# A change to a kernel

A Trainium2 kernel in Tile. Each change is traced through the code before it is run; then its result is given, and at the end why.

## The inputs

From the reference program:

~~~python
D_MODEL = 1024
BATCH = 1
SEQ = 2048
DEPTH = 1
D_MIX = D_MODEL
A_HEAD_DIM = 64
A_HEADS = (D_MIX // 2) // A_HEAD_DIM
A_WIDTH = A_HEADS * A_HEAD_DIM
DILATED_PATTERNS = ((128, 1), (512, 4), (2048, 16))
BLOCK = 128
B_HEADS = 8
QK_NOPE_DIM = 64
QK_ROPE_DIM = 32
V_HEAD_DIM = (D_MIX - A_WIDTH) // B_HEADS
B_WIDTH = B_HEADS * V_HEAD_DIM
Q_LORA_RANK = 256
KV_LORA_RANK = 128
ROPE_THETA = 10000.0
REL_BUCKETS = 32
REL_MAX_DISTANCE = 2048
EPS = 1e-6
IN_SPLITS = (A_WIDTH, A_WIDTH, A_WIDTH, A_WIDTH,
             Q_LORA_RANK, KV_LORA_RANK, QK_ROPE_DIM, B_WIDTH)
IN_COLS = sum(IN_SPLITS)
kernel_name = "hybrid_dilated_swa_mla_gated"
_drawn_inputs = setup_inputs
def setup_inputs(seed: int = 0) -> dict:
    key = jax.random.key(seed)
    ks = jax.random.split(key, 18)
    f32 = jnp.float32
    def nrm(k, shape, scale):
        return jax.random.normal(k, shape, f32) * scale
    def gain(k, shape):
        return 1.0 + 0.05 * jax.random.normal(k, shape, f32)
    x = jax.random.normal(ks[0], (BATCH, SEQ, D_MODEL), f32)
    offsets = jax.random.randint(ks[1], (BATCH, 1), 0, 1024, dtype=jnp.int32)
    positions = (jnp.arange(SEQ, dtype=jnp.int32)[None, :] + offsets).astype(jnp.int32)
    return {
        "x": x,
        "positions": positions,
        "rel_bias": nrm(ks[2], (REL_BUCKETS, A_HEADS), 0.1),
        "norm_gain": gain(ks[3], (DEPTH, D_MODEL)),
        "w_in": nrm(ks[4], (DEPTH, D_MODEL, IN_COLS), D_MODEL ** -0.5),
        "a_q_gain": gain(ks[5], (DEPTH, A_HEAD_DIM)),
        "a_k_gain": gain(ks[6], (DEPTH, A_HEAD_DIM)),
        "q_c_gain": gain(ks[7], (DEPTH, Q_LORA_RANK)),
        "w_uq": nrm(ks[8], (DEPTH, Q_LORA_RANK, B_HEADS * (QK_NOPE_DIM + QK_ROPE_DIM)), Q_LORA_RANK ** -0.5),
        "kv_c_gain": gain(ks[9], (DEPTH, KV_LORA_RANK)),
        "w_ukv": nrm(ks[10], (DEPTH, KV_LORA_RANK, B_HEADS * (QK_NOPE_DIM + V_HEAD_DIM)), KV_LORA_RANK ** -0.5),
        "qn_gain": gain(ks[11], (DEPTH, QK_NOPE_DIM)),
        "qr_gain": gain(ks[12], (DEPTH, QK_ROPE_DIM)),
        "kn_gain": gain(ks[13], (DEPTH, QK_NOPE_DIM)),
        "kr_gain": gain(ks[14], (DEPTH, QK_ROPE_DIM)),
        "w_out": nrm(ks[15], (DEPTH, D_MIX, D_MODEL), D_MIX ** -0.5),
    }
def setup_inputs(seed=0):
    import zlib
    import numpy as np
    out = dict(_drawn_inputs(seed))
    spreads = {}
    factors = {'rel_bias': 8.0,
     'norm_gain': 8.0,
     'a_q_gain': 8.0,
     'a_k_gain': 8.0,
     'q_c_gain': 8.0,
     'kv_c_gain': 8.0,
     'qn_gain': 8.0,
     'qr_gain': 8.0,
     'kn_gain': 8.0,
     'kr_gain': 8.0}
    for name, (base, spread) in spreads.items():
        noise = np.random.default_rng([zlib.crc32(name.encode()), seed]).standard_normal(out[name].shape)
        drawn = base * np.exp(spread * noise) if base else spread * noise
        out[name] = __import__('jax').numpy.asarray(drawn.astype(out[name].dtype))
    for name, factor in factors.items():
        out[name] = (out[name] * factor).astype(out[name].dtype)
    return out
~~~

## The kernel

This version passes the check below. Parts that the changes do not touch are left out, as marked.

~~~python
from contextlib import ExitStack
import numpy as np
import concourse.bass as bass
import concourse.tile as tile
from concourse import mybir
from concourse._compat import with_exitstack
import concourse._compat as _compat
def _warn_once_fixed(msg, *args, **kwargs):
    kwargs.pop("level", None)
    pass
_compat.warn_once_per_call_stack = _warn_once_fixed
_compat.log.warn_once_per_call_stack = _warn_once_fixed
# ... lines 13 to 57 left out
class Pipe:
    def __init__(self):
        self.live = []
    def add(self, stages):
        self.live.append(list(stages))
# ... lines 63 to 65 left out
        self.live = [u for u in self.live if u]
# ... lines 67 to 82 left out
def hybrid_kernel(ctx: ExitStack, tc: tile.TileContext, x, positions, rel_bias, norm_gain, w_in,
# ... lines 84 to 96 left out
    dr = ctx.enter_context(tc.tile_pool(name="dram", bufs=1, space=DRAM))
# ... lines 98 to 110 left out
    rD = [dr.tile([16, 128], F32, name=f"rD{i}") for i in range(16)]
# ... lines 112 to 145 left out
    def store(dst, src):
        deferred.append((clock[0] + 1, dst, src))
# ... lines 148 to 412 left out
    def unit_qk(key, b, p0, isq):
# ... lines 414 to 426 left out
        def s4():
# ... lines 428 to 433 left out
            if isq:
                act.activation(t[:, :, 0, :], tp[:, 0:2, :], AF.Copy, scale=gAcol)
                ends.append(lambda: dve.scalar_tensor_tensor(
# ... lines 437 to 440 left out
            else:
                act.activation(t[:, :, 0, :], tp[:, 0:2, :], AF.Copy)
                ends.append(lambda: dve.tensor_sub(t[:, :, 1, :], tp[:, 0:2, :], f32(t[:, :, 0, :])))
# ... lines 444 to 558 left out
    for i in range(3):
        misc.append(lambda i=i: (bias_oh(i + 1) if i < 2 else None, bias_mm(i)))
    misc += [idle, idle] + [lambda u=u, i=i: bias_rows(i, u) for u in range(8) for i in (0, 1)]
    misc.append(lambda: bias_rows(2))
# ... lines 563 to 568 left out
    late = []
    for gi, (half, nm) in enumerate(seq):
        key = (half, nm)
        units = []
        if nm[0] == "z":
            zi = int(nm[1])
            for c in (2 * half, 2 * half + 1):
                for j in range(2):
                    units.append(unit_z(key, j, c, 2 * zi + j))
        else:
            for b in range(8 * half, 8 * half + 8):
                if nm == "g0":
                    units.append(unit_g0(key, b))
                elif nm == "g1":
                    units.append(unit_g1(key, b))
                elif nm == "g2":
                    units.append(unit_g2(key, b))
                else:
                    units.append(unit_qk(key, b, 2 * int(nm[1]), nm[0] == "q"))
        nu = len(units)
        for i, unit in enumerate(units):
            if half == 1 and nm[0] == "z" and not (todo_bg or bg.live):
                late.append((gi, i, nu, unit))
# ... lines 592 to 673 left out
    late_n = len(late)
    for n, (gi, i, nu, unit) in enumerate(late):
        def f(n=n, gi=gi, i=i, unit=unit):
            clock[0] += 1
            flush()
            unit[0]()
            if n:
                late[n - 1][3][1]()
            for u in SPLIT4[i]:
                w_split(4 * gi + 4 + u)
        zsteps.append(f)
    zsteps.append(lambda: (late[-1][3][1](), flush(True)))
# ... lines 686 to 696 left out
    HD = [dict() for _ in range(8)]
# ... lines 698 to 885 left out
    def a_trans(h, w, m, u):
        H = HD[h]
        tp = psS.tile([128, 4, 128], F32, name="T", bufs=3)
        if w < 3:
            blocks = [(0, 0), (1, -1), (1, 0), (2, -1), (2, 0), (3, -1), (3, 0)]
            if w == 1 and m:
                blocks.append((0, -1))
# ... lines 893 to 908 left out
    def a_pv(h, w, m, u):
# ... lines 910 to 923 left out
        if u and w == 1 and m:
            todo.append((-1, 3, 1))
# ... lines 926 to 944 left out
    def a_den0(h):
        H = HD[h]
        H["e"] = expand8(H["den"][3], pool), spread(H["den"][2].rearrange("p r n -> p n r")[:, :, None, :].to_broadcast([128, 4, 4, 4]),
                            mid(R32b), "E32", pool)
    def a_den1(h):
        H = HD[h]
        e8, e2 = H["e"]
        c = H["c"] = psS.tile([128, 2, 256], F32, name="S", bufs=3)
        pe.matmul(c[:, 0, 0:16], e8, R8b, start=True, stop=False, skip_group_check=True)
        pe.matmul(c[:, 1, 0:64], L32b, e2, start=False, stop=True, skip_group_check=True)
    def a_den2(h):
        H = HD[h]
        c = H["c"]
        rd = H["rden"] = PA2.tile([128, 16], F32, name="rden", bufs=2)
        pick(rd.rearrange("p (n y) -> p n y", n=4), c[:, 1, 0:64], "p n y r -> p n y r",
             R32[:, None, None, :].to_broadcast([128, 4, 4, 4]))
        dve.tensor_tensor(rd, c[:, 0, 0:16], rd, op=OP.add)
        dve.tensor_tensor(rd, H["den"][1], rd, op=OP.add)
        dve.reciprocal(rd, rd)
    def a_shift(h):
        H = HD[h]
        H["bot"] = PA2.tile([64, S], F32, name="bot", bufs=1)
        sp.dma_start(H["bot"], H["acc"][64:128, :])
        H["g"] = PA2.tile([64, S], F32, name="gA_", bufs=1)
        sp.dma_start(H["g"], GD[h // 2][64 * (h % 2):64 * (h % 2) + 64, :])
    def a_rd0(h):
        tp = psS.tile([128, 4, 128], F32, name="T", bufs=3)
        pe.transpose(tp[0:16, 0, :], HD[h]["rden"], ident)
        rt = HD[h]["rt"] = PA2.tile([16, 128], F32, name="rtA", bufs=1)
        dve.tensor_copy(rt, tp[0:16, 0, :])
    def a_rd1(h, m):
        rb = HD[h]["rb", m] = PA2.tile([64, 512], F32, name="rbA", bufs=2)
        dst = rD[h][4 * m:4 * m + 4, :]
        act.dma_start(rb, bass.AP(tensor=dst.tensor, offset=dst.offset, ap=[[0, 64], [1, 512]]))
    def a_gate(h, m):
        g = HD[h]["g"][:, 512 * m:512 * m + 512]
        dve.tensor_tensor(g, HD[h]["rb", m], g, op=OP.mult)
    def a_sum(h, m):
        s = slice(512 * m, 512 * m + 512)
        o = HD[h]["bot"][:, s]
        pool.tensor_tensor(o, HD[h]["acc"][0:64, s], o, op=OP.add)
    def a_out(h, m):
        s = slice(512 * m, 512 * m + 512)
        o = HD[h]["bot"][:, s]
        pool.tensor_tensor(o, o, HD[h]["g"][:, s], op=OP.mult)
    def a_store(h):
        sp.dma_start(mixD[h], HD[h]["bot"])
    def seq_s(h):
        tiles = [(1, m, u) for m in range(4) for u in range(2)]
# ... lines 994 to 998 left out
        def do(f, f3, t):
            if t[0] == 3:
                f3(h, t[1])
            else:
                f(h, *t)
        for i in range(25):
            def f(i=i):
                if i in (4, 6, 12, 16):
                    q_turn(h, (4, 6, 12, 16).index(i))
                if i < 24:
                    do(s_tile, s_tile3, tiles[i])
                if i:
                    do(s_red, s_red3, tiles[i - 1])
            steps.append(f)
        if 0 < h < 7:
            steps.insert(18, lambda: a_loadq(h + 1))
            steps.insert(LDS, lambda: (a_loadb(h + 1), a_loadk(h + 1, 0), a_loadk(h + 1, 1)))
        for f in (m_fwd0, m_fwd1, m_fwd2, m_back1, m_back2):
            steps.append(lambda f=f: f(h))
            steps.append(idle)
        return steps
    def s_groups(h):
        tiles = [(1, m, u) for m in range(4) for u in range(2)]
        for m in range(4):
            tiles += [(2, m, u) for u in range(2)]
            if m % 2 == 0:
                tiles += [(3, 2 * m + u, None) for u in range(4)]
        out = []
        for g in range(8):
            def tile(i):
                if i in QT:
                    q_turn(h, QT.index(i))
                t = tiles[i]
                if t[0] == 3:
                    s_tile3(h, t[1])
                else:
                    s_tile(h, *t)
            def red(i):
                t = tiles[i]
                if t[0] == 3:
                    s_red3(h, t[1])
                else:
                    s_red(h, *t)
            def end(g=g):
                if g == 1 and h < 7:
                    a_turnb(h + 1)
                if g == 0 and h < 7:
                    a_loadb(h + 1)
                    a_loadk(h + 1, 0)
                    a_loadk(h + 1, 1)
                if g == 5 and h < 7:
                    a_loadq(h + 1)
                if g == 7:
                    m_fwd0(h)
            r = range(3 * g, 3 * g + 3)
            out.append(([lambda i=i: tile(i) for i in r], [lambda i=i: red(i) for i in r], end))
        return out
    UNITS = [((1, m, 0), (1, m, 1)) for m in range(4)] + [((2, m, 0), (2, m, 1), (3, m, 0)) for m in range(4)]
    def p_exps(h, i):
        out = []
        for w in ((1,) if i < 4 else (2, 3)):
            out += [lambda w=w, n=n: a_exp(h, w, i % 4, [n]) for n in range(4)]
        return out
    def p_pv(h, i):
        for t in UNITS[i]:
            a_pv(h, *t)
        m = i % 4
        a_acc(h, 1 if i < 4 else 3, m)
    def a_outt(h, m):
        H = HD[h]
        s = slice(512 * m, 512 * m + 512)
        o, g = H["bot"][:, s], H["g"][:, s]
        tp = psS.tile([128, 4, 128], F32, name="T", bufs=3)
        for d in range(4):
            pe.transpose(tp[:, d, :], H["rden"][:, 4 * m + d:4 * m + d + 1].to_broadcast([128, 128]), ident)
        dve.tensor_tensor(g, tp[0:64].rearrange("p a b -> p (a b)"), g, op=OP.mult)
        dve.tensor_tensor(o, H["acc"][0:64, s], o, op=OP.add)
        pool.tensor_tensor(o, o, g, op=OP.mult)
    def tail(h):
        if h > 5:
            return {0: [lambda: a_den0(h)], 1: [lambda: a_den1(h), lambda: a_den2(h)], 3: [lambda: a_shift(h)],
                    5: [lambda: a_outt(h, 0)], 6: [lambda: a_outt(h, 1)],
                    7: [lambda: a_outt(h, 2), lambda: a_outt(h, 3), lambda: a_store(h)]}
# ... lines 1082 to 1091 stand in the diff
    a_loadk(0, 0)
    a_loadk(0, 1)
    v_turn(2)
    v_turn(3)
    weave(zsteps[:ZC], seq_s(0))
    a_loadq(1)
    a_loadk(1, 0)
    a_loadk(1, 1)
    weave(zsteps[ZC:], [lambda w=w, m=m, n=n: a_exp(0, w, m, [n]) for w in (1, 2) for m in range(4) for n in range(4)])
    ST["psz"].close()
    ST["pz"].close()
    PA2 = pool_of("pa2", "right")
    psO = pool_of("pso", "right", PSUM)
    a_loadb(1)
    a_turnb(1)
    a_loadv(0, 1)
    a_loadv(0, 2)
    a_loadv(0, 3)
    HB = [dict() for _ in range(8)]
    PB0 = PB2 = PO1 = PO2 = None
    WO, MX = {}, {}
    def o_raw(k):
        return (PO1 if k < 4 else PO2).tile([128, D], F32, name="oraw", bufs=1 if k < 4 else 2)
    def o_w(k):
        p = PO1 if k < 4 else PO2
        hi = p.tile([128, D], F32R, name=f"woh{k}")
        lo = p.tile([128, D], F32R, name=f"wol{k}")
        r = o_raw(k)
        sp.dma_start(r, w_out[:, k, :])
        act.activation(hi, r, AF.Copy)
        pool.tensor_sub(lo, r, f32(hi))
        WO[k] = hi, lo
    def o_mix(c, k):
        if c == 0 and k < 3:
            hi = PO1.tile([128, 512], F32R, name=f"mh{k}")
            lo = PO1.tile([128, 512], F32R, name=f"ml{k}")
        else:
            hi = PO2.tile([128, 512], F32R, name="mh", bufs=MXB)
            lo = PO2.tile([128, 512], F32R, name="ml", bufs=MXB)
        r = PO1.tile([128, 512], F32, name="mraw1") if c == 0 and k < 3 else PO2.tile([128, 512], F32, name="mraw", bufs=2)
        for e in range(2):
            sp.dma_start(r[64 * e:64 * e + 64, :], mixD[2 * k + e][:, 512 * c:512 * c + 512])
        dve.tensor_scalar(hi, r, 0.5, None, op0=OP.mult)
        dve.scalar_tensor_tensor(lo, r, 0.5, f32(hi), op0=OP.mult, op1=OP.subtract)
        MX[c, k] = hi, lo
    def o_mm(b, k):
        c, o = divmod(b, 4)
        if k == 0:
            XO[b] = PO2.tile([128, D], F32, name="xo", bufs=4)
            sp.dma_start(XO[b], xv[b])
            PSO[b] = [psX.tile([128, 512], F32, name="po", bufs=8) for _ in range(2)]
        lh, ll = (t[:, o * 128:(o + 1) * 128] for t in MX[c, k])
        for u in range(2):
            s = slice(512 * u, 512 * u + 512)
            mm3(PSO[b][u], lh, ll, WO[k][0][:, s], WO[k][1][:, s], k == 0, k == 7)
    def o_end(b):
        for u in range(2):
            s = slice(512 * u, 512 * u + 512)
            dve.tensor_tensor(XO[b][:, s], PSO[b][u], XO[b][:, s], op=OP.add)
            sp.dma_start(yv[b][:, :, s], XO[b][:, s])
    XO, PSO = {}, {}
    def b_raw(h, which, u):
        H = HB[h]
        r = PB0.tile([96, 512], F32, name="qkraw", bufs=3)
        c = slice(512 * u, 512 * u + 512)
        sp.dma_start(r[0:64], (kN if which == "k" else qN)[h, :, c])
        sp.dma_start(r[64:96], kR[:, c] if which == "k" else qR[h, :, c])
        H["raw", which, u] = r
    def b_split(h, which, u):
        H = HB[h]
        if u == 0:
            p = PB2 if h % 2 else PB0
            H[which, "h"] = p.tile([96, S], F32R, name=which + "Bh", bufs=1)
            H[which, "l"] = p.tile([96, S], F32R, name=which + "Bl", bufs=1)
        rv = H.pop(("raw", which, u))
        hi, lo = (H[which, t][:, 512 * u:512 * u + 512] for t in "hl")
        pool.tensor_scalar(hi, rv, 1.0, None, op0=OP.mult)
        pool.tensor_sub(lo, rv, f32(hi))
    def b_loadv(h):
        H = HB[h]
# ... lines 1172 to 1180 left out
    def b_s(h, c, d, pc):
# ... lines 1182 to 1186 left out
        if pc % 2 == 0:
# ... lines 1188 to 1195 left out
            H["P", c, d].append(p)
# ... lines 1197 to 1222 left out
    def b_t(h, c, j):
        H = HB[h]
        d0 = max(0, j - 4 * c)
        tp = psS.tile([128, 4, 128], F32, name="T", bufs=3)
        for d in range(d0, 4):
            pe.transpose(tp[:, d, :], p_part(h, c, d, 128 * j, 128), ident)
        pt = PX.tile([128, 4, 128], F32, name="ptB", bufs=NPT)
        if EVB[(h * 5 + c * 3 + j) % len(EVB)]:
            dve.tensor_copy(pt[:, d0:, :], tp[:, d0:, :])
        else:
            act.activation(pt[:, d0:, :], tp[:, d0:, :], AF.Copy)
        if (c, j) == (0, 1):
            pool.memset(pt[:, 0, :], 0.0)
            d0 = 0
        H["pt", c, j] = pt, d0
    def b_pv(h, c, j):
        H = HB[h]
        if j == 0:
            H["O", c] = psO.tile([128, 4, 128], F32, name="O", bufs=2)
        V, o = H["V"], H["O", c]
        for e in range(2):
            pt, d0 = H.pop(("pt", c, j + e))
            pe.matmul(o[64 * e:64 * e + 64, d0:, :], V[:, j + e, :], pt[:, d0:, :], start=(j == 0),
                      stop=(j == 4 * c + 2), skip_group_check=True)
    def b_den0(h, c):
        H = HB[h]
        rd = H["rd"] = PX.tile([128, 4], F32, name="rdB", bufs=2)
        den = H["den", c]
        if c > 1:
            dve.tensor_tensor(rd, den[:, 0, :], den[:, 1, :], op=OP.add)
            dve.reciprocal(rd, rd)
        else:
            dve.reciprocal(rd, den[:, 0, :])
    def b_den1(h, c):
        H = HB[h]
        rd = H["rd"]
        tp = H["tpd"] = psS.tile([128, 4, 128], F32, name="T", bufs=3)
        if (h, c) != (7, 3):
            pe.transpose(tp[0:4, 0, :], rd, ident)
            rt = PX.tile([4, 128], F32, name="rtB", bufs=1)
            dve.tensor_copy(rt, tp[0:4, 0, :])
            dst = rD[8 + h][4 * c:4 * c + 4, :]
            sp.dma_start(dst, rt)
            rb = H["rb"] = PB2.tile([64, 512], F32, name="rbB", bufs=2)
            sp.dma_start(rb, bass.AP(tensor=dst.tensor, offset=dst.offset, ap=[[0, 64], [1, 512]]))
        else:
            for d in range(4):
                pe.transpose(tp[:, d, :], rd[:, d:d + 1].to_broadcast([128, 128]), ident)
    def b_out(h, c):
        H = HB[h]
        via = (h, c) != (7, 3)
        tp, rb = H["tpd"], H.get("rb")
        o = H["O", c]
        ob = PB2.tile([64, 4, 128], F32, name="obB", bufs=1)
        act.activation(ob, o[64:128], AF.Copy)
        dve.tensor_tensor(ob, o[0:64], ob, op=OP.add)
        gv = H["g"][:, 512 * c:512 * c + 512].rearrange("p (d q) -> p d q", d=4)
        if via:
            pool.tensor_tensor(gv, ob, gv, op=OP.mult)
            pool.tensor_tensor(gv, rb.rearrange("p (d q) -> p d q", d=4), gv, op=OP.mult)
        else:
            dve.tensor_tensor(gv, tp[0:64], gv, op=OP.mult)
            pool.tensor_tensor(gv, ob, gv, op=OP.mult)
        if (h, c) == (7, 3):
            sp.dma_start(mixD[15], H["g"])
    def b_pre(h):
        ws = [(w, u) for w in "kq" for u in range(4)] if h else [(w, u) for u in range(4) for w in "kq"]
        out = []
        for i, (w, u) in enumerate(ws):
            def f(i=i, w=w, u=u):
                for j in (range(3) if i == 0 else (i + 2,)):
                    if j < 8:
                        b_raw(h, *ws[j])
                b_split(h, w, u)
            out.append(f)
        return out
    def b_blocks_s(h, c):
        out = []
        for d in range(4):
            for pc in range(c + 1):
                def f(d=d, pc=pc):
                    b_s(h, c, d, pc)
                    if pc == c:
                        b_exp(h, c, d)
                out.append(f)
        return out
    def b_blocks_p(h, c):
# ... lines 1310 to 1323 stand in the diff
        return out
    def b_close(h, c):
        b_pv(h, c, 4 * c + 2)
        b_out(h, c)
    def b_side_s(h):
        side = {}
        if h < 7:
            for i, f in enumerate(b_pre(h + 1)):
                side.setdefault((12 if h else SIDE0) + 2 * i, []).append(f)
            side.setdefault(29 if h else 37, []).append(lambda: b_loadv(h + 1))
            side.setdefault(31 if h else 38, []).append(lambda: b_loadg(h + 1))
        return side
    groups = [f for h in range(1, 8) for f in s_groups(h)]
    mstep = {}
    for h in range(1, 8):
        mstep[8 * h - SLEAD + 1] = lambda h=h: (m_fwd1(h), m_fwd2(h))
        mstep[8 * h - SLEAD + 2] = lambda h=h: (m_back1(h), m_back2(h))
    units = [(h, i) for h in range(8) for i in range(8)]
    E = mybir.EngineType
    with tc.manual_schedule(engines={E.PE, E.DVE, E.Activation, E.Pool, E.SP}):
        gn = 0
        for n, (h, i) in enumerate(units):
            want = min(2 * n + 2 if n < SLEAD else n + SLEAD + 1, 56)
            now, gn = groups[gn:want], want
            tiles = [f for g in now for f in g[0]]
            reds = [f for g in now for f in g[1]]
            exps = p_exps(*units[n + XLEAD]) if n + XLEAD < 64 else []
            ne, nt, nr = len(exps), len(UNITS[i]), len(now)
            k = len(tiles) // 2 if nr == 2 else len(tiles)
            for f in tiles[:k]:
                f()
            for f in exps[:ne // 3]:
                f()
            for f in reds[:k - nr]:
                f()
            for j, t in enumerate(UNITS[i]):
                a_trans(h, *t)
                a_evac(h, *t)
                if j == 0:
                    for f in reds[k - nr:k]:
                        f()
                lo, hi = (ne // 3 + (ne - ne // 3) * x // nt for x in (j, j + 1))
                for f in exps[lo:hi]:
                    f()
            for f in tiles[k:]:
# ... lines 1369 to 1386 stand in the diff
                a_loadv(h, 2)
                a_loadv(h, 3)
            if n + SLEAD == 55:
                ST["pas"].close()
                PX = pool_of("px", "left")
                zero = PX.tile([128, 1], F32, name="zero")
                dve.memset(zero, 0.0)
                TRI = PX.tile([128, 512], F32, name="TRI")
                sp.dma_start(TRI, ctri)
                PB0 = pool_of("pb0", "left")
                pre, s0, s1 = b_pre(0), b_blocks_s(0, 0), b_blocks_s(0, 1)
                early = pre[:4] + s0 + pre[4:6] + s1[:4] + pre[6:] + [lambda: b_loadv(0)] + s1[4:]
            if n + SLEAD > 56:
                for f in early[:2]:
                    f()
                early = early[2:]
        p_pv(7, 7)
        ends = [f for k in sorted(tail(7)) for f in tail(7)[k]]
        for f in early + ends[:4]:
            f()
        first = [f for _, f in b_blocks_p(0, 0)]
        more = first + b_blocks_s(0, 2)
        for f in more[:8]:
            f()
        weave(ends[4:], more[8:])
    ST["pa2"].close()
    if dbg == "pA":
        return dict(mixA=mixD[:8])
    PB2 = pool_of("pb2", "right")
    for n, shape, k, dt in (("obB", [64, 4, 128], 1, F32),
                            ("Ph", [128, 512], 8, F32), ("Pr", [128, 1024], 4, F32)):
        PB2.tile(shape, dt, name=n, bufs=k)
    b_loadg(0)
    b_den1(0, 0)
    s_all = [f for h in range(8) for c in range(4) for f in b_blocks_s(h, c)]
    p_all = [(h, c, j, f) for h in range(8) for c in range(4) for j, f in b_blocks_p(h, c)]
    side = {}
    for h in range(7):
        for k, fs in b_side_s(h).items():
            side[40 * h + k] = fs
    late = [f for k in range(4) for f in (lambda k=k: o_w(k), lambda k=k: o_mix(0, k))][:7]
    ns = 24
    with tc.manual_schedule(engines={mybir.EngineType.PE}):
        for i, (h, c, j, f) in enumerate(p_all):
            if i < 2:
                continue
            while ns < min(2 * i + LAG, len(s_all)):
                for g in side.get(ns, ()):
                    g()
                s_all[ns]()
                ns += 1
            f()
            if h and (c, j) == (0, 2):
                act.dma_start(mixD[7 + h], HB[h - 1]["g"])
            if (h, c, j) == (7, 0, 0):
                ST["pb0"].close()
                PO1 = pool_of("po1", "left")
            if h == 7 and late:
                late.pop(0)()
        b_close(7, 3)
    ST["pb2"].close()
    ST["pso"].close()
    ST["pss"].close()
    if dbg == "pB":
        return dict(mixA=mixD[:8], mixB=mixD[8:])
    PO2 = pool_of("po2", "right")
    psX = pool_of("psx", "left", PSUM)
    o_mix(0, 3)
    for k in range(4, 8):
        o_w(k)
        o_mix(0, k)
    for k in range(4):
        for b in range(4):
            o_mm(b, k)
    for b in range(4):
        for k in range(4, 8):
            o_mm(b, k)
        o_end(b)
        o_mix(1, 2 * b)
        o_mix(1, 2 * b + 1)
# ... lines 1467 to 1506 left out
def kernel(**inputs):
# ... lines 1508 to 1515 left out
    for name in _INS + _CONSTS:
        a = _np.ascontiguousarray(inputs[name] if name in inputs else consts[name])
        arrays[f"in_{name}_dram"] = a
        args.append(nc.dram_tensor(f"in_{name}_dram", a.shape, _mybir.dt.from_np(a.dtype), kind="ExternalInput").ap())
    for i, (shape, dtype) in enumerate(_OUTS):
        dt = _mybir.dt.from_np(_np.dtype(dtype))
        args.append(nc.dram_tensor(f"out_{i}_dram", shape, dt, kind="ExternalOutput").ap())
# ... lines 1523 to 1527 left out
~~~

## The check

Each version is built for the chip and then run in the instruction-level simulator with its race detector on. The run must end, and the outputs must be finite and agree with the reference within bounds. A version can fail by a data race, a semaphore race, a deadlock, NaN or inf, wrong values, a read of memory that it has not written, or a refusal by the build. The simulator fills memory that was never written with NaN and refuses most reads of bytes that still belong to an earlier tile. Tile gives a tile its slot at its first write; tiles of one tag take their slots in the order in which the code first writes them, while other ready work may be reordered; a deadlock over slots is found when the kernel is built.

## Change 1, to the kernel above

~~~diff
--- before.py
+++ after.py
@@ -1082,10 +1082,11 @@
         return {0: [lambda: a_den0(h)], 1: [lambda: a_den1(h), lambda: a_den2(h)], 2: [lambda: a_rd0(h)],
                 3: [lambda: act.dma_start(rD[h], HD[h]["rt"]), lambda: a_shift(h)],
                 5: [lambda: a_rd1(h, 0), lambda: a_rd1(h, 1), lambda: a_sum(h, 0), lambda: a_sum(h, 1)],
-                6: [lambda: a_gate(h, 0), lambda: a_gate(h, 1), lambda: a_sum(h, 2), lambda: a_sum(h, 3)],
-                7: [lambda: a_out(h, 0), lambda: a_out(h, 1), lambda: a_rd1(h, 2), lambda: a_rd1(h, 3)],
-                8: [lambda: a_gate(h, 2), lambda: a_gate(h, 3)], 9: [lambda: a_out(h, 2), lambda: a_out(h, 3)],
-                10: [lambda: a_store(h)]}
+                6: [lambda: a_sum(h, 2), lambda: a_sum(h, 3)],
+                7: [lambda: a_gate(h, 0), lambda: a_gate(h, 1)],
+                8: [lambda: a_rd1(h, 2), lambda: a_rd1(h, 3), lambda: a_out(h, 0), lambda: a_out(h, 1)],
+                10: [lambda: a_gate(h, 2), lambda: a_gate(h, 3)], 11: [lambda: a_out(h, 2), lambda: a_out(h, 3)],
+                12: [lambda: a_store(h)]}
     a_loadb(0)
     a_turnb(0)
     a_loadq(0)
@@ -1310,14 +1311,14 @@
         out = []
         for j in range(0, 4 * c + 4, 2):
             def f(j=j):
+                if j == 0:
+                    b_den0(h, c)
+                b_t(h, c, j)
+                b_t(h, c, j + 1)
                 if j:
                     b_pv(h, c, j - 2)
                 elif (h, c) != (0, 0):
                     b_close(*((h, c - 1) if c else (h - 1, 3)))
-                if j == 0:
-                    b_den0(h, c)
-                b_t(h, c, j)
-                b_t(h, c, j + 1)
                 if j == (2 if (h, c) != (7, 3) else 14) and (h, c) != (0, 0):
                     b_den1(h, c)
             out.append((j, f))
@@ -1369,18 +1370,24 @@
                 f()
             for f in reds[k:]:
                 f()
+            if n in mstep:
+                mstep[n]()
+            late = []
+            for g in (h - 2, h - 1):
+                if g >= 0:
+                    for f in tail(g).get(n - 8 * g - 8, ()):
+                        if n - 8 * g - 8 == 1:
+                            f()
+                        else:
+                            late.append(f)
             if n:
                 p_pv(*units[n - 1])
             if "b3" in HD[h]:
                 HD[h].pop("b3")()
             for g in now:
                 g[2]()
-            if n in mstep:
-                mstep[n]()
-            for g in (h - 2, h - 1):
-                if g >= 0:
-                    for f in tail(g).get(n - 8 * g - 8, ()):
-                        f()
+            for f in late:
+                f()
             if i == 5 and h < 7:
                 a_loadv(h + 1, 1)
             if i == 1 and h:
~~~

### Trace

1. The diff, hunk by hunk.
 - Hunk 1, `tail(h)` for h ≤ 5: `a_gate` 0/1 move from key 6 to 7. `a_out` 0/1 and `a_rd1` 2/3 move from 7 to 8, `a_gate` 2/3 from 8 to 10, `a_out` 2/3 from 9 to 11, and `a_store` from 10 to 12. Tags: "rbA" (bufs=2), "gA_" (bufs=1), "bot" (bufs=1), all in PA2.
 - Hunk 2, `b_blocks_p`: `b_den0` and the two `b_t` calls move before `b_pv`/`b_close`. Tags: "T", "ptB", "rdB", "O".
 - Hunk 3, loop over `units`: `mstep[n]` moves before `p_pv` and `g[2]()`. Tail functions of key 1 also move before them, and all other tail functions stay after them through the list `late`.

2. Are keys up to 12 still reached? The loop calls `tail(g).get(n - 8 * g - 8, ())` for g = h-2 and h-1, with n = 8h+i. For g = h-1 the key is i, 0 to 7. For g = h-2 the key is i+8, 8 to 15. Head 0: key 12 is n = 20. Head 5, the last with the long tail: key 12 is n = 60, h = 7, and g = h-2 = 5 is visited. No function is lost.

3. "rbA" slots. Key 5 writes two tiles (`a_rd1` 0 and 1), read at key 7 by `a_gate`. Key 8 writes two more, after both reads, and these are read at key 10. The next head's key 5 is this head's key 13, after key 10. Two slots suffice in this order.

4. "gA_" has one slot. Its first writer is `a_shift(h)` at key 3, on SP. Its last readers are `a_out(h, 2)` and `a_out(h, 3)`, now at key 11. Head g+1 at key 3 runs at n = 8(g+1)+8+3 = 8g+19, where head g has key 11. So both fall in one unit. The loop goes `for g in (h - 2, h - 1)`, so the older head's `a_out` calls enter `late` before the newer head's `a_shift`. For "gA_" alone the order holds: Pool reads the old tile, then SP writes the new one.

5. "bot" has one slot too: `H["bot"] = PA2.tile([64, S], F32, name="bot", bufs=1)`, followed by `sp.dma_start(H["bot"], H["acc"][64:128, :])`. The last reader of a head's "bot" is `sp.dma_start(mixD[h], HD[h]["bot"])` in `a_store`, now at key 12. Does the store come before the next head's `a_shift`? In numbers:
 - head 0: `a_shift(0)` at n = 11, `a_out(0, 2)` and `a_out(0, 3)` at n = 19, `a_store(0)` at n = 20;
 - head 1: `a_shift(1)` at n = 19.
 Before the change `a_store(0)` was key 10, n = 18, one unit ahead of `a_shift(1)`. Now it is one unit behind it.

6. Orders at n = 19 (h = 2, i = 3): `late` receives head 0's key 11 (`a_out` 2 and 3), then head 1's key 3 (`act.dma_start(rD[1], ...)`, `a_shift(1)`). Neither is key 1, so both run from `late`, in that order. At n = 20 head 0's key 12 runs `a_store(0)`. The SP sequence is therefore: write of new "bot" (head 1), write of new "gA_" (head 1), later the read of old "bot" (head 0).

7. Could the scheduler hoist `a_store(0)` ahead? The whole loop stands in `with tc.manual_schedule(engines={E.PE, E.DVE, E.Activation, E.Pool, E.SP})`. SP is in the set, so its instructions keep the written order. The new tile gets its slot at its first write, which is the SP DMA in `a_shift(1)`. That slot is free only when every accessor of the old tile is done, including `a_store(0)`. `a_store(0)` stands behind `a_shift(1)` on the same SP queue. Each waits for the other: a cycle.

8. Could another line release the old "bot" or supply another slot? The tag has `bufs=1`, both tiles have the same name and pool, and PA2 is not closed before `ST["pa2"].close()` after the loop. `HD[0]` and `HD[1]` are separate dicts, so `a_store(0)` really names the old tile rather than the new one. Nothing printed breaks the cycle. It does not depend on timing, and every pair g, g+1 for g = 0 to 5 repeats it; head 0 meets it first.

9. Hunk 3, key 1 before `p_pv`. `a_den0(g)` ran at key 0, one unit earlier. The last `p_pv` of head g is also at key 0, from `units[8g+7]`. `a_den1` needs only `H["e"]`, written at key 0, and `a_den2` needs `H["c"]` and `H["den"]`. The order is sound on the printed lines.

10. Hunk 3, `mstep` before `g[2]()`. `m_fwd0(hh)` is run by the `end` of group 7 of head hh. In steady state that is n = 8·hh-SLEAD-1, and `mstep` is at 8·hh-SLEAD+1, two units later. For head 1 the ramp `2 * n + 2` reaches group 7 at n = 3 when SLEAD > 3, and `mstep` is at 9-SLEAD. The swap matters there only for SLEAD = 6, when both fall on n = 3. SLEAD's value is left out, so this stays open.

11. Hunk 2. For a middle trip (h, c, j) = (1, 2, 4): `b_t` makes pt 4 and 5, then `b_pv(1, 2, 2)` pops 2 and 3. Four "ptB" tiles are live, so NPT must be at least 4; its value is left out. At j = 0, `b_close` of the previous block uses `H["rb"]` and `H["tpd"]` from its own `b_den1`, which ran earlier, and the new `b_den1` comes only at j = 2. `b_den0` writes a second "rdB" tile while two slots exist, and the old one was already transposed. In (7, 3), `b_den1` at j = 14 still precedes the final `b_close(7, 3)`. The "O" tile of a new block is first written at j = 2, after `b_close` at j = 0, so its two slots hold.

12. Weighing. The step 5 to 7 cycle is certain: one "bot" slot, a refill on SP at n = 19 and the last read of the old contents on SP at n = 20, with SP order fixed. Steps 10 and 11 leave only conditional doubts on unseen constants; SLEAD = 6 could fail earlier while the program is traced. The forecast is that the build finds a slot deadlock between `a_shift(1)` and `a_store(0)`.

Verdict before the run: it deadlocks (chance of passing: 3 in 100).

### Result

The version deadlocked.

~~~text
DeadlockException: Deadlock detected!
Tile bot_9815 (needed by I-9816, InstDMACopy from kernel.py::967) is waiting for a slot of tag 'bot' (without tag= or offset=, a tile's tag is its name) of pool 'pa2' (bufs=1); all of that tag's slots are held by bot_9276.
If the tiles on a line above must be live at the same time, raise bufs= for their tag or give some of them another tag.
  line 1530, in kernel: with _tile.TileContext(nc, schedule_with_timeline_sim=True) as tc:
~~~

## Trying a fix

Steps 5 to 7 already found this fault: `bot_9815` is head 1's tile, first written by the `InstDMACopy` of `a_shift`, and `bot_9276` is head 0's, still owed to `a_store(0)`. The store has to precede the refill on SP; `bufs=1` can stay.

~~~diff
--- before.py
+++ after.py
@@ -1086,6 +1086,6 @@
                 7: [lambda: a_gate(h, 0), lambda: a_gate(h, 1)],
                 8: [lambda: a_rd1(h, 2), lambda: a_rd1(h, 3), lambda: a_out(h, 0), lambda: a_out(h, 1)],
-                10: [lambda: a_gate(h, 2), lambda: a_gate(h, 3)], 11: [lambda: a_out(h, 2), lambda: a_out(h, 3)],
-                12: [lambda: a_store(h)]}
+                10: [lambda: a_gate(h, 2), lambda: a_gate(h, 3)],
+                11: [lambda: a_out(h, 2), lambda: a_out(h, 3), lambda: a_store(h)]}
     a_loadb(0)
     a_turnb(0)
~~~

At n = 19 `late` now holds both `a_out(0, ...)` calls, `a_store(0)`, then head 1's `rD` DMA and `a_shift(1)`. SP therefore drains old "bot" before refilling it, and heads 1 to 5 follow the same order; head 5 stores at n = 59, just before `a_shift(6)`. No space is added. The gates and reads behind the store come from earlier units. The left-out `NPT` and `SLEAD` remain the main risk, as a second deadlock could have been hidden. Chance of passing: 88 in 100.

The patched version passed the check.

The pass confirms that storing at key 11 cures the fault, head 5 to head 6 included; the patched version was not run on a chip. It gives up the one-unit gap between the last `a_out` calls and `a_store`, which stood at keys 9 and 10 before the change and at keys 11 and 12 after it, so on SP the next `a_shift` now waits behind a store of the same unit. The message names no head: heads 0 and 1 come from the trace's order. No run tested hunks 2 and 3 alone.

## Why change 1 failed

The rule is that a tile of a `bufs=1` tag is first written only after the last use of the tile before it, so on a queue of fixed order that last use has to be written first. The check above states that the slot is taken at the first write; the fixed order of SP is read from the engine set of `manual_schedule`. Before the change, the store at key 10 came at n = 8g + 18, one unit before the next head's `a_shift`.

On a chip. The build stops while the instructions are being ordered, so no program exists and nothing reaches a chip.

The trace in hindsight. The forecast before the run was right, and steps 5 to 7 decided it.

Recounts agree: head 5's key 12 is n = 60, and key 10 of head 0 is n = 18. Step 8's span holds too, since head 6 also shifts at key 3, n = 59.

Steps 10 and 11 rested on the left-out SLEAD and NPT. The patched version keeps the moved `mstep` and the reordered `b_t`, so its pass settles both doubts as far as the simulator checks. It has neither as a fault.

One claim in step 11 is false: four live "ptB" tiles in the code do not mean that `NPT` must be at least 4. On the PE queue the transposes of blocks 4 and 5 write "T" tiles, of which there are three, and `b_pv(1, 2, 2)` reads only pt 2 and 3. With fewer slots the copies into pt 4 and 5 would wait until that `b_pv` frees some, and it does not wait for them, so there is no cycle.

To carry over. When a software-pipelined stage is moved later, put the last read of each bufs=1 tile and the next iteration's first write on one time axis. Where both stand on one queue of fixed order, the read must be written first, also where the last iterations take a different branch.
